# Four modulated transformer layers with mixed attention, convolution and gated feed-forward

A Trainium2 kernel in Tile, and a series of changes to it. Each change is traced through the code, then its result is given.

The kernel runs layer1 twice and layer2 twice, each a modulated norm, a mixing part with residual, a second norm and a gated feed-forward. Weights are taken in the order of `wlist`: `load_units` loads units ahead of use into raw tiles, and the layer weights are split by ScalarE and VectorE into float32r `hi` and `lo` halves, whose three products TensorE accumulates in PSUM. Each layer has a modulation tile `modT` of 48 columns: shift, scale and gate for each half, eight columns apiece. A column is written either by a matrix unit, where unit u gives columns 2u and 2u + 1 through `mod_calc`, called by the start block or by `fill`, or by a VectorE dot product in `dots` during an earlier ffn. All semaphores and slot releases are generated from the tile accesses as the code traces them, so a column must be written in the code ahead of the `norm` or `resid` that reads it.

## The inputs

The reference program's inputs, by name, type and shape:

~~~text
x: float32 [1, 256, 1024]
c: float32 [1, 1024]
ctx: float32 [1, 256, 1024]
c_ctx: float32 [1024]
w_mod: float32 [2, 1024, 6144]
b_mod: float32 [2, 6144]
norm1_g: float32 [2, 1024]
w_in: float32 [2, 1024, 2560]
ln_v_g: float32 [2, 256]
ln_v_b: float32 [2, 256]
w_s: float32 [2, 4, 128, 128]
b_s: float32 [2, 4, 128]
q_norm_g: float32 [2, 64]
k_norm_g: float32 [2, 64]
lam_q1: float32 [2, 64]
lam_k1: float32 [2, 64]
lam_q2: float32 [2, 64]
lam_k2: float32 [2, 64]
subln_g: float32 [2, 128]
conv_w: float32 [2, 31, 256]
conv_b: float32 [2, 256]
ln_c_g: float32 [2, 256]
ln_c_b: float32 [2, 256]
w_out: float32 [2, 1024, 1024]
norm2_g: float32 [2, 1024]
w_gate: float32 [2, 1024, 2816]
w_val: float32 [2, 1024, 2816]
ffn_conv_w: float32 [2, 3, 2816]
ffn_conv_b: float32 [2, 2816]
w_down: float32 [2, 2816, 1024]
c_2: float32 [1, 1024]
positions_2: int32 [1, 256]
ada_w_2: float32 [2, 1024, 6144]
ada_b_2: float32 [2, 6144]
norm1_g_2: float32 [2, 1024]
w_in_2: float32 [2, 1024, 6733]
b_in_2: float32 [2, 6733]
rel_bias_2: float32 [2, 5, 257]
w_branch_2: float32 [2, 1024, 1024]
w_out_2: float32 [2, 1024, 1024]
norm2_g_2: float32 [2, 1024]
w_ffn_in_2: float32 [2, 1024, 5632]
w_ffn_out_2: float32 [2, 2816, 1024]
final_g_2: float32 [1024]
~~~

## The kernel

This version passes the check below. Parts that the changes do not touch are left out, as marked.

~~~python
import math
from contextlib import ExitStack, contextmanager
import numpy as np
import concourse.bass as bass
import concourse.tile as tile
from concourse import mybir
F32 = mybir.dt.float32
F32R = mybir.dt.float32r
I32 = mybir.dt.int32
AF = mybir.ActivationFunctionType
ALU = mybir.AluOpType
AX = mybir.AxisListType
PSUM = bass.MemoryType.PSUM
D = 1024
NC = 8
DFF = 2816
EPS = 1e-6
NEG = -1e30
GELU_C = math.sqrt(2.0 / math.pi)
GROUPS = ((0, 8), (8, 8), (16, 6))
TMQ_W = (256, 256, 80, 256, 256, 256)
TMV_W = (256, 256, 256, 256)
# ... lines 23 to 38 left out
for _n, _w in (("b_mod", 48), ("n1", 8), ("n2", 8), ("bfm", 34)):
    CP2[_n] = (_o, _o + _w)
    _o += _w
CP2_N = _o
C0_N = 128 + 128 + 128 + 8
C1_N = 512 + 384
INV1 = np.asarray([1065353216, 1058010522, 1050798235, 1043732615, 1036831949, 1030116803, 1023510242, 1016180025,
                   1008981770, 1001931932, 995049015, 988353832, 981668463, 974350870, 967166815, 960132947],
                  np.uint32).view(np.float32)
INV2 = np.asarray([0x3F800000, 0x3E4693AF, 0x3D1A08C8, 0x3BEEF74E, 0x3AB95D22, 0x398FC8F8, 0x385F10C4, 0x372D07A7],
                  np.uint32).view(np.float32)
LATE_CONV = 600
ORDER = {0: "q0 k0 v0 q1 s k1 s v1 s c0 s c1 t s a0 s a1 f s g f f f s f f n f f".split(),
         1: "q0 k0 v0 q1 s k1 s v1 c0 s c1 t a0 a1 s g n".split()}
FILL_MIX, FILL_OUT, FILL_DOWN = 0, {("a", 0): 4, ("a", 1): 5, ("b", 0): 4, ("b", 1): 4}, 5
FILL_PAIR0 = (0, 1, 1, 1, 1, 0, 0, 0, 0, 0, 0)
DOTS = {("a", 0): [(("a", 1), f) for f in range(48)],
        ("a", 1): [(("b", 0), f) for f in range(30, 40)] + [(("b", 1), f) for f in range(10, 20)],
        ("b", 0): [(("b", 1), f) for f in range(20, 40)]}
WI = "q0 k0 v0 q1 k1 v1 c0 c1 a0 a1".split()
DOT_PAIR = {("a", 0): 5, ("a", 1): 2, ("b", 0): 2}
class Kern:
    def __init__(self, nc, tc, A, out, dbg=None):
        self.nc, self.tc, self.A, self.out = nc, tc, A, out
        self.dbg = dbg or {}
        self.uid = 0
    def nm(self, s):
        self.uid += 1
        return f"{s}_{self.uid}"
    def T(self, pool, shape, tag, dt=F32, bufs=None):
        kw = {} if bufs is None else {"bufs": bufs}
        return pool.tile(shape, dt, tag=tag, name=self.nm(tag), **kw)
    def P(self, tag):
        return self.ps[tag].tile([128, 512], F32, tag=tag, name=self.nm("ps" + tag))
    def probe(self, name, ap):
        if name in self.dbg:
            self.nc.sync.dma_start(self.dbg[name], ap)
    def act(self, out, in_, func, **kw):
        self.nc.scalar.activation(out, in_, func, **kw)
    def ts(self, out, in0, s1, s2=None, op0=ALU.mult, op1=None):
        if s2 is None:
            self.nc.vector.tensor_scalar(out, in0, s1, None, op0=op0)
        else:
            self.nc.vector.tensor_scalar(out, in0, s1, s2, op0=op0, op1=op1)
    def tt(self, out, a, b, op):
        self.nc.vector.tensor_tensor(out, a, b, op=op)
    def stt(self, out, in0, s, in1, op0, op1):
        self.nc.vector.scalar_tensor_tensor(out, in0, s, in1, op0=op0, op1=op1)
    def mm(self, out, lhsT, rhs, start, stop):
        self.nc.tensor.matmul(out, lhsT, rhs, start=start, stop=stop)
    def tr(self, out, in_):
        self.nc.tensor.transpose(out, in_, self.ident[:])
    @contextmanager
    def late(self, by):
        p = self.tc.cur_priority
        self.tc.cur_priority = p + by
        yield
        self.tc.cur_priority = p + (self.tc.cur_priority - p - by)
    def rsqrt(self, x, n, pool=False):
        y = self.T(self.small, [128, n], f"rs_y{n}")
        a = self.T(self.small, [128, n], f"rs_a{n}")
        t = self.T(self.small, [128, n], f"rs_t{n}")
        self.ts(y[:].bitcast(I32), x.bitcast(I32), -0.5, float(0x5F3759DF), ALU.mult, ALU.add)
        if pool:
            g = self.nc.gpsimd
            g.tensor_scalar(t[:], x, -0.5, None, op0=ALU.mult)
            for _ in range(3):
                g.tensor_tensor(a[:], y[:], y[:], op=ALU.mult)
                g.tensor_tensor(a[:], a[:], t[:], op=ALU.mult)
                g.tensor_scalar(a[:], a[:], 1.5, None, op0=ALU.add)
                g.tensor_tensor(y[:], y[:], a[:], op=ALU.mult)
            return y
        self.ts(t[:], x, -0.5)
        for _ in range(3):
            self.tt(a[:], y[:], y[:], ALU.mult)
            self.tt(a[:], a[:], t[:], ALU.mult)
            self.stt(y[:], a[:], 1.5, y[:], ALU.add, ALU.mult)
        return y
    def load_units(self, n):
        while self.loaded < min(n, self.wend):
            src, kc, w, kind = self.wlist[self.loaded]
            pieces, o = [], 0
            shapes = [(kc, 128)] * (w // 128) if kind == "c" else [(4, w)] * (kc // 4)
            for nk, nw in shapes:
                raw = self.T(self.rawp, [128, nk, nw], "raw")
# ... lines 124 to 126 left out
                if kind not in ("c", "k"):
                    pieces.append(raw)
                    continue
                hi = self.T(self.hlp, [128, nk, nw], "whi", F32R)
                lo = self.T(self.hlp, [128, nk, nw], "wlo", F32R)
                hv, lv = hi[:].rearrange("p k w -> p (k w)"), lo[:].rearrange("p k w -> p (k w)")
                self.act(hv, rv, AF.Copy)
                self.tt(lv, rv, hv.bitcast(F32), ALU.subtract)
                pieces.append((hi, lo))
            self.units.append((pieces, kc))
            self.loaded += 1
    def unit(self, mod=False):
        i = self.used
        assert (self.wlist[i][3] not in ("c", "k")) == mod, (i, self.wlist[i][3])
        self.load_units(i + 1 + self.ahead)
        self.used += 1
        u = self.units[i]
        self.units[i] = None
        return u
    def mm_fm(self, ps, unit, c0, rhs, kcs=None, parts=None, order=None, first=True, last=True):
        pieces, kc = unit
        hi, lo = pieces[c0 // 128]
        lst = []
        for k in range(kc):
            if kcs is not None and k not in kcs:
                continue
            rows = slice(0, 128) if parts is None or k not in parts else parts[k]
            lst.append((hi[rows, k, :], lo[rows, k, :], *rhs(k, rows)))
        if order is not None:
            lst = [lst[i] for i in order]
        n = len(lst)
        for i, (wh, wl, rh, rl) in enumerate(lst):
            self.mm(ps, wh, rh, first and i == 0, False)
            self.mm(ps, wh, rl, False, False)
            self.mm(ps, wl, rh, False, last and i == n - 1)
    def mm_tm(self, ps, unit, lhs):
        pieces, kc = unit
        for k in range(kc):
            hi, lo = pieces[k // 4]
            hh, hl = lhs(k)
            self.mm(ps, hh, hi[:, k % 4, :], k == 0, False)
            self.mm(ps, hl, hi[:, k % 4, :], False, False)
            self.mm(ps, hh, lo[:, k % 4, :], False, k == kc - 1)
    def mod_calc(self, key, u, halves, tag="md"):
        _, stat, modT, cp = self.mods[key]
        ps = self.P(tag)
# ... lines 173 to 183 left out
        self.tt(m, m, cp[0][:, b0:b0 + 2].unsqueeze(2).to_broadcast([128, 2, 2]), ALU.add)
    def dots(self, n):
        dotq, cond, pool = self.dot_of
        for _ in range(min(n, len(dotq))):
            key, f = dotq.pop(0)
            _, _, modT, cp = self.mods[key]
            w = self.T(pool, [128, D], "dw", bufs=2)
            self.nc.sync.dma_start(w[:], self.A["wmt"][2 * (key[0] == "b") + key[1] - 1, f])
            ss = (0, 1) if key[0] == "a" and f < 16 else (0,)
            for s in ss:
                j = w if s == ss[-1] else self.T(pool, [128, D], "dw", bufs=2)
                self.nc.vector.tensor_tensor_reduce(j[:], w[:], cond[2 if key[0] == "b" else s][:], 1.0, 0.0, ALU.mult,
                                                    ALU.add, accum_out=modT[:, f, s:s + 1])
            b = cp[0][:, cp[1] + f:cp[1] + f + 1]
            self.ts(modT[:, f, 0:len(ss)], modT[:, f, 0:len(ss)], b, op0=ALU.add)
    def fill(self, n):
        for _ in range(n):
            if self.used < len(self.wlist) and self.wlist[self.used][3] not in ("c", "k"):
                key, u = self.wlist[self.used][3]
                self.mod_calc(key, u, self.unit(mod=True)[0])
    def sq_add(self, s, c):
        x = self.x[s][:, c, :]
        if c == 0:
            self.acc[s] = self.T(self.tmp, [128, 256], "acc", bufs=2)
            self.act(self.acc[s][:], x, AF.Square)
        else:
            sq = self.T(self.tmp, [128, 256], "t1")
            self.act(sq[:], x, AF.Square)
            self.tt(self.acc[s][:], self.acc[s][:], sq[:], ALU.add)
    def norm_rb(self, s):
        acc = self.acc[s]
        ps = self.P("tp")
        for b in range(2):
            self.mm(ps[:, b:b + 1], acc[:, 128 * b:128 * b + 128], self.ones[:, 0:1], True, True)
        t = self.T(self.small, [128, 2], "nst")
        self.ts(t[:], ps[:, 0:2], 1.0 / D, EPS, ALU.mult, ALU.add)
        r = self.rsqrt(t[:], 2)
        dg = self.T(self.tmp, [128, 2, 128], "t1")
        for b in range(2):
            self.ts(dg[:, b, :], self.ident[:], r[:, b:b + 1])
        pb = self.P("tp")
        self.mm(pb[:, 0:256], self.ones[:], dg[:].rearrange("p b t -> p (b t)"), True, True)
        return pb
    def norm(self, streams, key, gcol, sh, sc, h, step=8):
        modT = self.mods[key][2]
        cp = self.mods[key][3][0]
        pbs = [self.rb.pop(s, None) or self.norm_rb(s) for s in streams]
        a = {s: self.T(self.small, [128, 8], "nA") for s in streams}
        for c in range(NC):
            for i, s in enumerate(streams):
                if c % step == 0:
                    self.stt(a[s][:, c:c + step], modT[:, 8 * sc + c:8 * sc + c + step, s], 1.0,
                             cp[:, gcol + c:gcol + c + step], ALU.add, ALU.mult)
                u = self.T(self.tmp, [128, 256], "t1")
                hi = h[:, c, 0, 256 * i:256 * i + 256]
                lo = h[:, c, 1, 256 * i:256 * i + 256]
                shc = modT[:, 8 * sh + c, s:s + 1]
                self.stt(u[:], self.x[s][:, c, :], a[s][:, c:c + 1], pbs[i][:, 0:256], ALU.mult, ALU.mult)
                self.act(hi, u[:], AF.Identity, bias=shc)
                self.stt(lo, u[:], shc, hi.bitcast(F32), ALU.add, ALU.subtract)
    def resid(self, ps, streams, key, g, m):
        modT = self.mods[key][2]
        for i, s in enumerate(streams):
            x = self.x[s][:, m, :]
            self.stt(x, ps[:, 256 * i:256 * i + 256], modT[:, 8 * g + m, s:s + 1], x, ALU.mult, ALU.add)
    def split(self, hi, lo, src, scale):
        self.act(hi, src, AF.Copy, scale=scale)
        self.stt(lo, src, scale, hi.bitcast(F32), ALU.mult, ALU.subtract)
    def layer1(self, l):
        nc, tc = self.nc, self.tc
        key = ("a", l)
        last = l == 1
        streams = (0,) if last else (0, 1)
        T = 256 * len(streams)
        lam_init = 0.8 - 0.6 * math.exp(-0.3 * l)
        cp = self.cp[key]
        W = lambda n: slice(*CP1[n])
        M = lambda n: slice(*CM1[n])
        h = self.T(self.hp, [128, 8, 2, 512], "h", F32R)
        self.norm((0, 1), key, CP1["n1"][0], 0, 1, h, step=2 if l == 0 else 8)
        if l == 0:
            self.probe("h0", h[:].bitcast(F32))
        with ExitStack() as es:
            mp = es.enter_context(tc.tile_pool(name=f"mix{l}", bufs=1))
            t2 = es.enter_context(tc.tile_pool(name=f"mixt{l}", bufs=1))
            w2 = lambda n=512: self.T(t2, [128, n], "w2", bufs=self.nw2)
            wE = lambda: self.T(t2, [128, 512], "wE", bufs=self.nwE)
            mixA = self.T(mp, [128, 2, 2, T], "mixA", F32R)
            mixB, mixC = {}, []
            cm = self.T(mp, [128, 256], "cm")
            nc.scalar.dma_start(cm[:], self.A["cm1"][l, :, 0:256])
            cma = self.T(mp, [128, CM1_N - 512], "cma")
            nc.scalar.dma_start(cma[:], self.A["cm1"][l, :, 512:CM1_N])
            MA = lambda n: slice(CM1[n][0] - 512, CM1[n][1] - 512)
# ... lines 278 to 283 left out
            self.act(lam[:, 2:4], lam[:, 0:2], AF.Exp)
            self.tt(lam[:, 0:1], lam[:, 2:3], lam[:, 3:4], ALU.subtract)
            self.ts(lam[:, 1:2], lam[:, 0:1], lam_init, -1.0, ALU.add, ALU.mult)
            gl = self.T(self.small, [128, 1], "gl")
# ... lines 288 to 308 left out
            def conv_in(c):
                u = self.unit()
                pa, pg = self.P("mm"), self.P("mm")
                self.mm_fm(pa[:, 0:T], u, 0, fm)
                self.mm_fm(pg[:, 0:T], u, 128, fm)
                th = w2()
                self.act(th[:, 0:T], pg[:, 0:T], AF.Tanh, scale=0.5)
                self.stt(cbuf[:, c, :, 15:271], th[:, 0:T].rearrange("p (s t) -> p s t", s=nS), 1.0,
                         pa[:, 0:T].rearrange("p (s t) -> p s t", s=nS), ALU.add, ALU.mult)
# ... lines 318 to 358 left out
            def vproj(u0):
                if not Vt:
                    Vt.append(self.T(mp, [128, 4, 512], "V"))
                V = Vt[0]
                u = self.unit()
                for pr in range(2):
                    ps = self.P("mm")
                    for b in range(2):
                        self.mm_tm(ps[:, 256 * b:256 * b + 256], u, tmb(2 * pr + b))
                    self.act(V[:, 2 * pr:2 * pr + 2, 256 * u0:256 * u0 + 256],
                             ps[:].rearrange("p (b d) -> p b d", b=2), AF.Copy)
            def attn(u0, qb):
# ... lines 371 to 375 left out
                V = Vt[0]
                for i in range(2):
                    hd = 2 * u0 + i
                    E = []
# ... lines 380 to 420 left out
            def gelu2(dst, ps):
                t = w2()
                th = w2()
                n = dst.shape[-1]
                self.act(t[:, 0:n], ps, AF.Square, scale=math.sqrt(0.044715))
                self.stt(t[:, 0:n], t[:, 0:n], 1.0, ps, ALU.add, ALU.mult)
                self.act(th[:, 0:n], t[:, 0:n], AF.Tanh, scale=GELU_C)
                self.stt(dst, th[:, 0:n], 1.0, ps, ALU.add, ALU.mult)
# ... lines 429 to 449 left out
            def gm_u():
                u2 = gm["u"] = self.T(mp, [128, 2, T], "u2")
                u = self.unit()
                for c in range(2):
                    ps = self.P("mm")
                    self.mm_fm(ps[:, 0:T], u, 128 * c, fm)
                    gelu2(u2[:, c, :], ps[:, 0:T])
# ... lines 457 to 481 left out
            def conv_taps():
                cy = self.T(mp, [128, 2, T], "cy")
                cyb.append(cy)
                for k in range(31):
                    for c in range(2):
                        yv = cy[:, c, :].rearrange("p (s t) -> p s t", s=nS)
                        iv = cbuf[:, c, :, k:k + 256]
                        if k == 0:
                            bias = cp[:, CP1["cb"][0] + c:CP1["cb"][0] + c + 1]
                            self.ts(yv, iv, cw[:, c, 0:1], bias, ALU.mult, ALU.add)
                        else:
                            self.stt(yv, iv, cw[:, c, k:k + 1], yv, ALU.mult, ALU.add)
            def conv_norm():
# ... lines 495 to 497 left out
                for pr in range(nS):
# ... lines 499 to 511 left out
                    for b in range(2):
                        self.ts(cn[:, 2 * pr + b, :], ps[:, 256 * b:256 * b + 256], mv[:, b, 0:1], r[:, b:b + 1],
                                ALU.subtract, ALU.mult)
                for c in range(2):
                    ps = self.P("tp")
# ... lines 517 to 522 left out
                    self.stt(z[:, 0:T], th[:, 0:T], 1.0, z[:, 0:T], ALU.add, ALU.mult)
                    self.split(mixC[0][:, c, 0, :], mixC[0][:, c, 1, :], z[:, 0:T], 0.5)
            todo = [(u0, qb) for u0 in range(2) for qb in range(2 * nS)]
            before = []
            def step():
                cur = attn(*todo.pop(0))
                if before:
                    attn_fin(*before.pop())
                before.append(cur)
            for w in ORDER[l]:
                if w[0] in "qk":
                    qk(w[0], int(w[1]), nS if w[0] == "q" else 2, qT if w[0] == "q" else kT)
                elif w[0] == "v":
                    vproj(int(w[1]))
                elif w[0] == "c":
                    conv_in(int(w[1]))
                elif w == "t":
                    with self.late(LATE_CONV):
                        conv_taps()
                elif w == "f":
                    self.fill(1)
                else:
                    {"s": step, "a0": gm_v, "a1": gm_u, "g": gate, "n": conv_norm}[w]()
            attn_fin(*before.pop())
            assert not todo
# ... lines 548 to 551 left out
            mk = {0: (mixA, 0), 1: (mixA, 1), 2: (mixB[0], 0), 3: (mixB[0], 1), 4: (mixB[1], 0), 5: (mixB[1], 1),
                  6: (mixC[0], 0), 7: (mixC[0], 1)}
            mx = lambda k, rows: tuple(mk[k][0][rows, mk[k][1], j, :] for j in range(2))
            for q in range(4):
                u = self.unit()
                for i in range(2):
                    m = 2 * q + i
                    ps = self.P("mm")
                    self.mm_fm(ps[:, 0:T], u, 128 * i, mx, order=(0, 1, 6, 7, 2, 3, 4, 5))
                    self.resid(ps, streams, key, 2, m)
                    for s in streams:
                        self.sq_add(s, m)
        self.fill(FILL_OUT[key])
        if l == 0:
            self.probe("xmid", self.x[0][:])
            self.probe("xcmid", self.x[1][:])
        self.ffn(key, streams, CP1["n2"][0], conv=True)
    def ffn(self, key, streams, gcol, conv):
        nc, tc = self.nc, self.tc
        nS = len(streams)
        T = 256 * nS
        cp = self.cp[key]
        h = self.T(self.hp, [128, 8, 2, T], "h", F32R)
        self.norm(streams, key, gcol, 3, 4, h)
        fm = lambda k, rows: (h[rows, k, 0, :], h[rows, k, 1, :])
        with ExitStack() as es:
            fp = es.enter_context(tc.tile_pool(name=self.nm("ffn"), bufs=1))
            w2 = lambda: self.T(fp, [128, T], "w2", bufs=self.nf2)
            hids = {}
            dotq = list(DOTS.get(key, ()))
            cond = {}
            self.dot_of = (dotq, cond, fp)
            def dot_prep():
                for i in sorted({2 if k[0] == "b" else i for k, _ in dotq for i in range(2)}):
                    cr = self.T(fp, [128, D], "dw", bufs=2)
                    ct = cond[i] = self.T(fp, [128, D], f"ct{i}")
                    nc.scalar.dma_start(cr[:], self.A["crep"][:, i, :])
                    self.act(ct[:], cr[:], AF.Tanh, scale=0.5)
                    self.stt(ct[:], ct[:], 1.0, cr[:], ALU.add, ALU.mult)
                    self.act(ct[:], ct[:], AF.Copy, scale=0.5)
            def pairs(g):
                c0, n = GROUPS[g]
                if nS == 2:
                    hid, p0 = self.T(fp, [128, n, 2, T], "hid", F32R, bufs=2), 0
                else:
                    hid, p0 = hids[0] if hids else self.T(fp, [128, 22, 2, T], "hid", F32R), c0
                hids[g] = hid
                for p in range(n // 2):
                    ug = self.unit()
                    pg = []
                    for i in range(2):
                        ps = self.P("mm")
                        self.mm_fm(ps[:, 0:T], ug, 128 * i, fm)
                        c = c0 + 2 * p + i
                        y, th = w2(), w2()
                        if conv:
                            o, b = CP1["fw"][0] + 3 * c, CP1["fb"][0] + c
                            self.act(y[:], ps[:, 0:T], AF.Identity, scale=cp[:, o + 1:o + 2], bias=cp[:, b:b + 1])
                            yv = y[:].rearrange("p (s t) -> p s t", s=nS)
                            pv = ps[:, 0:T].rearrange("p (s t) -> p s t", s=nS)
                            self.stt(yv[:, :, 1:256], pv[:, :, 0:255], cp[:, o:o + 1], yv[:, :, 1:256], ALU.mult, ALU.add)
                            self.stt(yv[:, :, 0:255], pv[:, :, 1:256], cp[:, o + 2:o + 3], yv[:, :, 0:255], ALU.mult, ALU.add)
                            self.act(th[:], y[:], AF.Tanh, scale=0.5)
                            self.stt(y[:], th[:], 1.0, y[:], ALU.add, ALU.mult)
                        else:
                            self.act(th[:], ps[:, 0:T], AF.Tanh, scale=0.5)
                            self.stt(y[:], th[:], 1.0, ps[:, 0:T], ALU.add, ALU.mult)
                        pg.append(y)
                    uv = self.unit()
                    for i in range(2):
                        ps = self.P("sc")
                        self.mm_fm(ps[:, 0:T], uv, 128 * i, fm)
                        y = pg[i]
                        self.tt(y[:], y[:], ps[:, 0:T], ALU.mult)
                        self.split(hid[:, p0 + 2 * p + i, 0, :], hid[:, p0 + 2 * p + i, 1, :], y[:], 0.5)
                    if key == ("a", 0):
                        self.fill(FILL_PAIR0[c0 // 2 + p])
                    if c0 // 2 + p == 0:
                        dot_prep()
                    else:
                        self.dots(DOT_PAIR.get(key, 0))
            def down(g):
                hid = hids[g]
                hd = lambda k, rows: (hid[rows, k, 0, :], hid[rows, k, 1, :])
                for q in range(4):
                    u = self.unit()
                    for i in range(2):
                        ps = self.P("mm")
                        self.mm_fm(ps[:, 0:T], u, 128 * i, hd)
                        self.resid(ps, streams, key, 5, 2 * q + i)
                        if g == 2:
                            for s in streams:
                                self.sq_add(s, 2 * q + i)
            def down_all():
                hid = hids[0]
                for q in range(4):
                    us = [self.unit() for _ in range(3)]
                    for i in range(2):
                        ps = self.P("mm")
                        for g in range(3):
                            c0 = GROUPS[g][0]
                            hd = lambda k, rows: (hid[rows, c0 + k, 0, :], hid[rows, c0 + k, 1, :])
                            self.mm_fm(ps[:, 0:T], us[g], 128 * i, hd, first=g == 0, last=g == 2)
                        self.resid(ps, streams, key, 5, 2 * q + i)
                        self.sq_add(0, 2 * q + i)
            if nS == 2:
                pairs(0)
                pairs(1)
                down(0)
                pairs(2)
                down(1)
                down(2)
            else:
                pairs(0)
                pairs(1)
                pairs(2)
                down_all()
            self.fill(FILL_DOWN)
            assert not dotq
    def layer2(self, l):
        nc, tc = self.nc, self.tc
        key = ("b", l)
        cp = self.cp[key]
        h = self.T(self.hp, [128, 8, 2, 256], "h", F32R)
        self.norm((0,), key, CP2["n1"][0], 0, 1, h)
        fm = lambda k, rows: (h[rows, k, 0, :], h[rows, k, 1, :])
        tmb = lambda b: (lambda k: (h[:, k, 0, 128 * b:128 * b + 128], h[:, k, 1, 128 * b:128 * b + 128]))
        with ExitStack() as es:
            mp = es.enter_context(tc.tile_pool(name=f"bm{l}", bufs=1))
            w2 = lambda: self.T(mp, [128, 512], "w2", bufs=self.nb2)
            tmq = self.T(mp, [128, 2, 1360], "tmq")
            tmv = self.T(mp, [128, 2, 1024], "tmv")
            bfm = self.T(mp, [128, 34], "bfm")
            self.ts(bfm[:, 0:5], cp[:, CP2["bfm"][0]:CP2["bfm"][0] + 5], 0.125)
            self.ts(bfm[:, 5:10], cp[:, CP2["bfm"][0] + 5:CP2["bfm"][0] + 10], 1.0)
            self.ts(bfm[:, 10:34], cp[:, CP2["bfm"][0] + 10:CP2["bfm"][0] + 34], 0.5)
            def tproj(dst, off, w, boff):
                br = self.T(mp, [128, 256], "br", bufs=2)
                nc.scalar.dma_start(br[:, 0:w], self.A["brow"][l, :, boff:boff + w])
                u = self.unit()
                ps = self.P("mm")
                for b in range(2):
                    self.mm_tm(ps[:, 256 * b:256 * b + w], u, tmb(b))
                self.tt(dst[:, :, off:off + w], ps[:].rearrange("p (b w) -> p b w", b=2)[:, :, 0:w],
                        br[:, 0:w].unsqueeze(1).to_broadcast([128, 2, w]), ALU.add)
# ... lines 697 to 700 left out
            def rope(v, H):
                cs = self.rope2[:, 0, :, :].unsqueeze(2).to_broadcast([128, 2, H, 8])
                sn = self.rope2[:, 1, :, :].unsqueeze(2).to_broadcast([128, 2, H, 8])
                x1, x2 = v[:, :, :, 0:8], v[:, :, :, 8:16]
                t = [w2()[:, 0:16 * H].rearrange("p (b h d) -> p b h d", b=2, d=8) for _ in range(4)]
                self.tt(t[0], x1, cs, ALU.mult)
                self.tt(t[1], x2, sn, ALU.mult)
                self.tt(t[2], x2, cs, ALU.mult)
                self.tt(t[3], x1, sn, ALU.mult)
                self.tt(x1, t[0], t[1], ALU.subtract)
                self.tt(x2, t[2], t[3], ALU.add)
            rope(tmq[:, :, 0:512].rearrange("p b (h d) -> p b h d", d=64), 8)
# ... lines 713 to 725 left out
            self.act(kiT, pt[:, 0:256], AF.Copy)
            def transp(dst, c0, n, src0, scale):
                pt = self.P("tp")
                for c in range(n):
                    for b in range(2):
                        self.tr(pt[:, 256 * c + 128 * b:256 * c + 128 * b + 128],
                                tmq[:, b, src0 + 128 * (c0 + c):src0 + 128 * (c0 + c) + 128])
                self.act(dst[:, c0:c0 + n, :], pt[:, 0:256 * n].rearrange("p (c t) -> p c t", c=n), AF.Copy, scale=scale)
            transp(qiT, 0, 2, 0, 1.0)
            transp(qiT, 2, 2, 0, 1.0)
# ... lines 736 to 796 left out
            U = self.c1[:, 0:512].rearrange("p (b t) -> p b t", b=2)
# ... lines 798 to 821 left out
            def pair(slot, heads):
# ... lines 823 to 829 left out
                for p in range(2):
# ... lines 831 to 854 left out
                    self.mm(pr[:, 128:256], v0, e[:, 128:256], True, False)
                    self.mm(pr[:, 128:256], v1, e[:, 256:384], False, True)
                self.act(ot[:, slot, 0, :], po[:, 0:256], AF.Copy)
                self.tt(ot[:, slot, 1, :], po[:, 0:256], ot[:, slot, 0, :].bitcast(F32), ALU.subtract)
            for c in range(3):
                pair(c, [(qaT[:, c, :], kaT[:, c, :], 64 * (2 * c + p), msk) for p in range(2)])
# ... lines 861 to 866 left out
            def dmask(hd):
                bl = w2()
                for b in range(2):
                    self.ts(bl[:, 128 * b:128 * b + 128], self.ones[:], nlf[:, b, hd:hd + 1])
                pF = self.P("tp")
                self.mm(pF[:, 0:256], bl[:, 0:128], U[:, 0, :], True, False)
                self.mm(pF[:, 0:256], bl[:, 128:256], U[:, 1, :], False, True)
                dm = self.T(mp, [128, 384], "dm", bufs=2)
                for t in range(2):
                    sl = slice(128 * t, 128 * t + 128 * (t + 1))
                    self.stt(dm[:, sl], pF[:, 0:128 * (t + 1)], Fq[:, t, hd:hd + 1], cmask[:, sl], ALU.add, ALU.add)
                return dm
            for c in range(2):
                pair(5 + c, [(qkT[:, 2 + c, :], qkT[:, 7 + c, :], 704 + 64 * (2 * c + p), dmask(2 * c + p)) for p in range(2)])
# ... lines 881 to 884 left out
            for q in range(12):
# ... lines 886 to 889 left out
                for i in range(2):
                    c = 2 * q + i
                    self.act(gt[:, c, :], ps[:, 256 * i:256 * i + 256], AF.Tanh, scale=0.5, bias=bfm[:, 10 + c:11 + c])
            self.fill(FILL_MIX)
            yt = self.T(self.hp, [128, 8, 2, 256], "h", F32R)
            of = lambda k, rows: (ot[rows, k, 0, :], ot[rows, k, 1, :])
            lo_, hi_ = {7: slice(0, 64)}, {7: slice(64, 128)}
            for q in range(4):
                u = self.unit()
                for i in range(2):
# ... lines 900 to 910 left out
                    self.stt(tb[:], gt[:, 16 + m, :], 1.0, pC[:, 0:256], ALU.add, ALU.mult)
                    self.tt(ta[:], ta[:], tb[:], ALU.add)
                    self.split(yt[:, m, 0, :], yt[:, m, 1, :], ta[:], 0.5)
            yf = lambda k, rows: (yt[rows, k, 0, :], yt[rows, k, 1, :])
            for q in range(4):
                u = self.unit()
                for i in range(2):
                    m = 2 * q + i
                    ps = self.P("mm")
                    self.mm_fm(ps[:, 0:256], u, 128 * i, yf)
                    self.resid(ps, (0,), key, 2, m)
                    self.sq_add(0, m)
        self.fill(FILL_OUT[key])
        if l == 0:
            self.probe("x2mid", self.x[0][:])
        self.ffn(key, (0,), CP2["n2"][0], conv=False)
    def rope_tables(self):
        nc = self.nc
        pos = self.T(self.cst, [128, 2], "pos", I32)
        nc.scalar.dma_start(pos[:], self.A["pos"])
        pf = self.T(self.cst, [128, 2], "posf")
        nc.vector.tensor_copy(pf[:], pos[:])
        ang = self.T(self.cst, [128, 2, 8], "ang")
        self.rope2 = self.T(self.cst, [128, 2, 2, 8], "rope2")
        for b in range(2):
# ... lines 936 to 938 left out
        MAGIC = 12582912.0
        self.ts(n[:], ang[:], 1.0 / (2 * math.pi))
        self.ts(n[:], n[:], MAGIC, op0=ALU.add)
        self.ts(n[:], n[:], -MAGIC, op0=ALU.add)
        c1 = 6.28125
        rem = 2 * math.pi - c1
        c2 = math.floor(rem * 2 ** 19) / 2 ** 19
        c3 = math.floor((rem - c2) * 2 ** 30) / 2 ** 30
        c4 = rem - c2 - c3
        rs = r[:, 1, :, :]
        self.stt(rs, n[:], -c1, ang[:], ALU.mult, ALU.add)
        for c in (c2, c3, c4):
            self.stt(rs, n[:], -c, rs, ALU.mult, ALU.add)
# ... lines 952 to 955 left out
        PI = 3.1415925
# ... lines 957 to 959 left out
    def run(self, upto=None):
        nc, tc, A = self.nc, self.tc, self.A
        with ExitStack() as es:
            pool = lambda n, **k: es.enter_context(tc.tile_pool(name=n, **k))
# ... lines 964 to 968 left out
            self.ps = {"mm": pool("psmm", bufs=2, space=PSUM), "sc": pool("pssc", bufs=2, space=PSUM),
                       "at": pool("psat", bufs=1, space=PSUM),
                       "tp": pool("pstp", bufs=2, space=PSUM), "md": pool("psmd", bufs=1, space=PSUM)}
            cst = self.cst
            c3 = self.T(cst, [128, 3, 8], "c3")
            nc.scalar.dma_start(c3[:], A["c3"])
            c0 = self.T(cst, [128, C0_N], "c0")
            nc.scalar.dma_start(c0[:], A["c0"])
            b1 = es.enter_context(ExitStack())
            xcp = b1.enter_context(tc.tile_pool(name="xcp", bufs=1))
            self.x = [self.T(p, [128, 8, 256], "x") for p in (self.xp, xcp)]
            for s in range(2):
                nc.scalar.dma_start(self.x[s][:], A["xs"][s])
            self.ident = c0[:, 0:128]
            self.rope1 = c0[:, 128:384]
            self.inv2 = c0[:, 384:392]
            self.ones = self.T(cst, [128, 128], "ones")
            nc.vector.memset(self.ones[:], 1.0)
# ... lines 987 to 1002 left out
            modq = [((b, l), u) for b in "ab" for l in range(2) for u in range(24) if ((b, l), 2 * u) not in dotted][8:]
            def md(n):
                for _ in range(min(n, len(modq))):
                    (b, l), u = modq.pop(0)
                    self.wlist.append((A["wm1" if b == "a" else "wm2"][l, u], 8, 256, ((b, l), u)))
            def wt(src, kind="c", kc=8, w=256):
                self.wlist.append((src, kc, w, kind))
            self.wlist, self.units, self.loaded, self.used = [], [], 0, 0
            def ffn_units(b, l):
                g, v, d0, d1 = A[f"fg{b}"][l], A[f"fv{b}"][l], A[f"fd{b}"][l], A[f"fe{b}"][l]
                def prs(gi):
                    for p in range(GROUPS[gi][0] // 2, (GROUPS[gi][0] + GROUPS[gi][1]) // 2):
                        wt(g[p])
                        wt(v[p])
                        if (b, l) == ("a", 0):
                            md(FILL_PAIR0[p])
                def dn(gi):
                    for q in range(4):
                        wt(d0[gi, q]) if gi < 2 else wt(d1[q], kc=6)
                if (b, l) == ("a", 0):
                    prs(0), prs(1), dn(0), prs(2), dn(1), dn(2)
                else:
                    prs(0), prs(1), prs(2)
                    for q in range(4):
                        wt(d0[0, q]), wt(d0[1, q]), wt(d1[q], kc=6)
                md(FILL_DOWN)
            marks = []
            for l in range(2):
                for w in ORDER[l]:
                    if w in WI:
                        wt(A["wi1"][l, WI.index(w)], "c" if w in ("c0", "c1", "a1") else "k")
                    elif w == "f":
                        md(1)
                for q in range(4):
                    wt(A["wo1"][l, q])
                md(FILL_OUT[("a", l)])
                ffn_units("a", l)
                marks.append(len(self.wlist))
            for l in range(2):
# ... lines 1042 to 1045 left out
                for q in range(17):
                    wt(A["wf2"][l, q])
                md(FILL_MIX)
                for q in range(4):
                    wt(A["wb2"][l, q])
                for q in range(4):
                    wt(A["wo2"][l, q])
                md(FILL_OUT[("b", l)])
                ffn_units("b", l)
                marks.append(len(self.wlist))
            assert not modq
            nc.scalar.dma_start(self.cp[("a", 1)][:], A["cp1"][1])
            self.acc, self.rb = [None, None], {}
            with tc.tile_pool(name="start", bufs=8) as sp:
                order = (0, 4, 1, 5, 2, 6, 3, 7)
                for i, u in enumerate(order):
                    raw = self.T(sp, [128, 8, 256], "sraw")
                    nc.sync.dma_start(raw[:].rearrange("p k w -> p (k w)"), A["wm1"][0, u])
                    self.mod_calc(("a", 0), u, (raw[:, 0:4, :], raw[:, 4:8, :]), ("md", "mm", "sc")[i % 3])
                for s in range(2):
                    for c in range(NC):
# ... lines 1067 to 1069 left out
            ring = lambda n, b: tc.tile_pool(name=n, bufs=b, side="right")
            self.hp = b1.enter_context(tc.tile_pool(name="hp1", bufs=1))
# ... lines 1072 to 1074 left out
            for l in range(2):
# ... lines 1076 to 1078 left out
                self.mods[("b", l)] = (A["wm2"][l], st2, mt, (cp, 0))
            with ring("raw0", 3) as self.rawp, ring("hl0", 4) as self.hlp:
                self.ahead, self.wend = 1, marks[0]
                self.layer1(0)
            self.probe("x0", self.x[0][:])
            self.probe("xc0", self.x[1][:])
            if upto == "L0":
                return
            cst = self.cst = pool("cst2", bufs=1, side="right")
            self.c1 = self.T(cst, [128, C1_N], "c1")
            nc.scalar.dma_start(self.c1[:], A["c1"])
            fg = self.T(cst, [128, 8], "fg")
            nc.scalar.dma_start(fg[:], A["fg"])
# ... lines 1092 to 1111 left out
def _fm(v):
    v = np.asarray(v)
    return np.ascontiguousarray(np.moveaxis(v.reshape(v.shape[:-1] + (-1, 128)), -1, 0))
def _units(w, kind="c"):
    K, N = w.shape
    if kind == "k":
        u = w.reshape(K // 128, 128, N // 256, 256).transpose(2, 1, 0, 3)
    else:
        u = w.reshape(K // 128, 128, N // 256, 2, 128).transpose(2, 1, 3, 0, 4)
    return np.ascontiguousarray(u.reshape(N // 256, 128, (K // 128) * 256))
def _rep(v):
    v = np.asarray(v).reshape(-1)
    return np.broadcast_to(v, (128, v.size))
def layout(I):
    f32 = np.float32
    A = {}
# ... lines 1128 to 1137 left out
    U = (t[:, None] <= t[None, :]).astype(f32).reshape(2, 128, 256).transpose(1, 0, 2).reshape(128, 512)
# ... lines 1139 to 1150 left out
    for l in range(2):
# ... lines 1152 to 1154 left out
        cp.append(np.concatenate([_fm(I["b_mod"][l]), _fm(I["norm1_g"][l]), _fm(I["norm2_g"][l]), cw, _fm(I["conv_b"][l]),
                                  _fm(I["ln_c_g"][l]), _fm(I["ln_c_b"][l]), _fm(I["subln_g"][l]), _fm(I["ln_v_g"][l]),
                                  _fm(I["ln_v_b"][l]), np.tile(qg[perm], 2)[:, None], np.tile(kg[perm], 2)[:, None], fw,
# ... lines 1158 to 1168 left out
    Q, K, V = 512 + qk, 1024 + qk, seg(1536, 512)
# ... lines 1170 to 1176 left out
    def ffn(b, wg, wv, wd):
        A["fg" + b] = np.stack([_units(wg[l]) for l in range(2)])
        A["fv" + b] = np.stack([_units(wv[l]) for l in range(2)])
        A["fd" + b] = np.stack([np.stack([_units(wd[l][1024 * g:1024 * g + 1024]) for g in range(2)]) for l in range(2)])
        A["fe" + b] = np.stack([_units(wd[l][2048:]) for l in range(2)])
# ... lines 1182 to 1214 left out
def kernel(**inputs):
# ... lines 1216 to 1221 left out
    A = {n: nc.dram_tensor(f"in_{n}", a.shape, _mybir.dt.from_np(a.dtype), kind="ExternalInput").ap()
         for n, a in arrays.items()}
    out = nc.dram_tensor("out", (8, 128, 256), F32, kind="ExternalOutput").ap()
# ... lines 1225 to 1230 left out
~~~

## The check

Each version is built for the chip and then run in the instruction-level simulator with its race detector on. The run must end, and the outputs must be finite and agree with the reference within bounds. A version can fail by a data race (a PSUM bank conflict among them), a semaphore race, a deadlock, NaN or inf, wrong values, a read of memory that it has not written, or a refusal by the build. The simulator fills memory that was never written with NaN and refuses most reads of bytes that still belong to an earlier tile. Tile gives a tile its slot at its first write; tiles of one tag take their slots in the order in which the code first writes them, while other ready work may be reordered; a deadlock over slots is found when the kernel is built.

## Change 1, to the kernel above

~~~diff
--- before.py
+++ after.py
@@ -48,15 +48,15 @@
 INV2 = np.asarray([0x3F800000, 0x3E4693AF, 0x3D1A08C8, 0x3BEEF74E, 0x3AB95D22, 0x398FC8F8, 0x385F10C4, 0x372D07A7],
                   np.uint32).view(np.float32)
 LATE_CONV = 600
-ORDER = {0: "q0 k0 v0 q1 s k1 s v1 s c0 s c1 t s a0 s a1 f s g f f f s f f n f f".split(),
+ORDER = {0: "q0 k0 v0 q1 s k1 s v1 s c0 s c1 t s a0 s a1 f s g f f f s f f n f f f f f f".split(),
          1: "q0 k0 v0 q1 s k1 s v1 c0 s c1 t a0 a1 s g n".split()}
-FILL_MIX, FILL_OUT, FILL_DOWN = 0, {("a", 0): 4, ("a", 1): 5, ("b", 0): 4, ("b", 1): 4}, 5
-FILL_PAIR0 = (0, 1, 1, 1, 1, 0, 0, 0, 0, 0, 0)
+FILL_MIX, FILL_OUT, FILL_DOWN = 0, {("a", 0): 2, ("a", 1): 2, ("b", 0): 2, ("b", 1): 2}, 2
+FILL_PAIR0 = (0, 1, 1, 0, 0, 0, 0, 0, 0, 0, 0)
 DOTS = {("a", 0): [(("a", 1), f) for f in range(48)],
-        ("a", 1): [(("b", 0), f) for f in range(30, 40)] + [(("b", 1), f) for f in range(10, 20)],
-        ("b", 0): [(("b", 1), f) for f in range(20, 40)]}
+        ("a", 1): [(("b", 0), f) for f in range(12, 44)],
+        ("b", 0): [(("b", 1), f) for f in range(4, 44)]}
 WI = "q0 k0 v0 q1 k1 v1 c0 c1 a0 a1".split()
-DOT_PAIR = {("a", 0): 5, ("a", 1): 2, ("b", 0): 2}
+DOT_PAIR = {("a", 0): 5, ("a", 1): 4, ("b", 0): 4}
 class Kern:
     def __init__(self, nc, tc, A, out, dbg=None):
         self.nc, self.tc, self.A, self.out = nc, tc, A, out
@@ -77,13 +77,12 @@
         self.nc.scalar.activation(out, in_, func, **kw)
     def ts(self, out, in0, s1, s2=None, op0=ALU.mult, op1=None):
         if s2 is None:
-            self.nc.vector.tensor_scalar(out, in0, s1, None, op0=op0)
-        else:
-            self.nc.vector.tensor_scalar(out, in0, s1, s2, op0=op0, op1=op1)
+            return self.nc.vector.tensor_scalar(out, in0, s1, None, op0=op0)
+        return self.nc.vector.tensor_scalar(out, in0, s1, s2, op0=op0, op1=op1)
     def tt(self, out, a, b, op):
-        self.nc.vector.tensor_tensor(out, a, b, op=op)
+        return self.nc.vector.tensor_tensor(out, a, b, op=op)
     def stt(self, out, in0, s, in1, op0, op1):
-        self.nc.vector.scalar_tensor_tensor(out, in0, s, in1, op0=op0, op1=op1)
+        return self.nc.vector.scalar_tensor_tensor(out, in0, s, in1, op0=op0, op1=op1)
     def mm(self, out, lhsT, rhs, start, stop):
         self.nc.tensor.matmul(out, lhsT, rhs, start=start, stop=stop)
     def tr(self, out, in_):
@@ -220,7 +219,7 @@
         r = self.rsqrt(t[:], 2)
         dg = self.T(self.tmp, [128, 2, 128], "t1")
         for b in range(2):
-            self.ts(dg[:, b, :], self.ident[:], r[:, b:b + 1])
+            self.chain = self.ts(dg[:, b, :], self.ident[:], r[:, b:b + 1])
         pb = self.P("tp")
         self.mm(pb[:, 0:256], self.ones[:], dg[:].rearrange("p b t -> p (b t)"), True, True)
         return pb
@@ -240,7 +239,7 @@
                 shc = modT[:, 8 * sh + c, s:s + 1]
                 self.stt(u[:], self.x[s][:, c, :], a[s][:, c:c + 1], pbs[i][:, 0:256], ALU.mult, ALU.mult)
                 self.act(hi, u[:], AF.Identity, bias=shc)
-                self.stt(lo, u[:], shc, hi.bitcast(F32), ALU.add, ALU.subtract)
+                self.normed = self.stt(lo, u[:], shc, hi.bitcast(F32), ALU.add, ALU.subtract)
     def resid(self, ps, streams, key, g, m):
         modT = self.mods[key][2]
         for i, s in enumerate(streams):
@@ -261,6 +260,9 @@
         M = lambda n: slice(*CM1[n])
         h = self.T(self.hp, [128, 8, 2, 512], "h", F32R)
         self.norm((0, 1), key, CP1["n1"][0], 0, 1, h, step=2 if l == 0 else 8)
+        if l:
+            with tc.issue_after(self.chain.ins):
+                self.fill(FILL_DOWN)
         if l == 0:
             self.probe("h0", h[:].bitcast(F32))
         with ExitStack() as es:
@@ -561,7 +563,6 @@
                     self.resid(ps, streams, key, 2, m)
                     for s in streams:
                         self.sq_add(s, m)
-        self.fill(FILL_OUT[key])
         if l == 0:
             self.probe("xmid", self.x[0][:])
             self.probe("xcmid", self.x[1][:])
@@ -573,6 +574,8 @@
         cp = self.cp[key]
         h = self.T(self.hp, [128, 8, 2, T], "h", F32R)
         self.norm(streams, key, gcol, 3, 4, h)
+        with self.tc.issue_after(self.chain.ins):
+            self.fill(FILL_OUT[key])
         fm = lambda k, rows: (h[rows, k, 0, :], h[rows, k, 1, :])
         with ExitStack() as es:
             fp = es.enter_context(tc.tile_pool(name=self.nm("ffn"), bufs=1))
@@ -626,10 +629,11 @@
                         self.split(hid[:, p0 + 2 * p + i, 0, :], hid[:, p0 + 2 * p + i, 1, :], y[:], 0.5)
                     if key == ("a", 0):
                         self.fill(FILL_PAIR0[c0 // 2 + p])
-                    if c0 // 2 + p == 0:
-                        dot_prep()
-                    else:
-                        self.dots(DOT_PAIR.get(key, 0))
+                    with tc.issue_after(self.normed.ins):
+                        if c0 // 2 + p == 0:
+                            dot_prep()
+                        else:
+                            self.dots(DOT_PAIR.get(key, 0))
             def down(g):
                 hid = hids[g]
                 hd = lambda k, rows: (hid[rows, k, 0, :], hid[rows, k, 1, :])
@@ -666,7 +670,6 @@
                 pairs(1)
                 pairs(2)
                 down_all()
-            self.fill(FILL_DOWN)
             assert not dotq
     def layer2(self, l):
         nc, tc = self.nc, self.tc
@@ -674,6 +677,8 @@
         cp = self.cp[key]
         h = self.T(self.hp, [128, 8, 2, 256], "h", F32R)
         self.norm((0,), key, CP2["n1"][0], 0, 1, h)
+        with tc.issue_after(self.chain.ins):
+            self.fill(FILL_DOWN)
         fm = lambda k, rows: (h[rows, k, 0, :], h[rows, k, 1, :])
         tmb = lambda b: (lambda k: (h[:, k, 0, 128 * b:128 * b + 128], h[:, k, 1, 128 * b:128 * b + 128]))
         with ExitStack() as es:
@@ -920,7 +925,6 @@
                     self.mm_fm(ps[:, 0:256], u, 128 * i, yf)
                     self.resid(ps, (0,), key, 2, m)
                     self.sq_add(0, m)
-        self.fill(FILL_OUT[key])
         if l == 0:
             self.probe("x2mid", self.x[0][:])
         self.ffn(key, (0,), CP2["n2"][0], conv=False)
@@ -1025,7 +1029,8 @@
                     prs(0), prs(1), prs(2)
                     for q in range(4):
                         wt(d0[0, q]), wt(d0[1, q]), wt(d1[q], kc=6)
-                md(FILL_DOWN)
+                if (b, l) != ("b", 1):
+                    md(FILL_DOWN)
             marks = []
             for l in range(2):
                 for w in ORDER[l]:
~~~

This change rebalances fills and dots, moves the FILL_OUT and FILL_DOWN fills behind the next norm, and orders fills and dots after recorded Vector instructions with issue_after. Two things are to be checked: whether a modulation unit loaded ahead into the raw0 ring is consumed while that ring is open, and whether every modT column that norm reads in ffn and layer2 is written before that read.

`marks[0]` counts the two FILL_DOWN units of ("a", 0), and with `self.ahead` at 1 the last `down(2)` unit loads the first of them into raw0. Its fill now stands in layer1 at l = 1, after the `with` block, but a tile's release depends on all its accessors, so the bytes hold.

DOTS covers ("b", 0) columns 12 to 43, so modq holds 16 units of ("a", 0), then ("b", 0) from unit 0 up. Twelve `f` fills write ("a", 0) columns 16 to 39 before its ffn norm reads 24 to 39. Layer ("a", 0) takes 18 units, FILL_OUT of ("a", 1) takes 2 and 3 of ("b", 0), and its FILL_DOWN 4 and 5, columns 8 to 11.

In layer2 that fill now follows norm, whose first stt reads modT columns 8 to 15 in one slice. Dots wrote 12 to 15 and nothing wrote 8 to 11. Columns 0 to 3 of ("b", 1) are also read early, but one layer later.

Verdict: it reads memory that it has not written, or goes out of bounds.

Result: the version read memory that it had not written, or went out of bounds.

~~~text
RuntimeError: Attempt to read data for sbuf tensor modb0_68_353 (id: 61) accessed memory that's partially uninitialized
~~~

## Change 2, to the kernel above

~~~diff
--- before.py
+++ after.py
@@ -48,15 +48,15 @@
 INV2 = np.asarray([0x3F800000, 0x3E4693AF, 0x3D1A08C8, 0x3BEEF74E, 0x3AB95D22, 0x398FC8F8, 0x385F10C4, 0x372D07A7],
                   np.uint32).view(np.float32)
 LATE_CONV = 600
-ORDER = {0: "q0 k0 v0 q1 s k1 s v1 s c0 s c1 t s a0 s a1 f s g f f f s f f n f f".split(),
+ORDER = {0: "q0 k0 v0 q1 s k1 s v1 s c0 s c1 t s a0 s a1 f s g f f f s f f n f f f f".split(),
          1: "q0 k0 v0 q1 s k1 s v1 c0 s c1 t a0 a1 s g n".split()}
-FILL_MIX, FILL_OUT, FILL_DOWN = 0, {("a", 0): 4, ("a", 1): 5, ("b", 0): 4, ("b", 1): 4}, 5
+FILL_MIX, FILL_OUT, FILL_DOWN = 0, {("a", 0): 2, ("a", 1): 2, ("b", 0): 2, ("b", 1): 2}, 2
 FILL_PAIR0 = (0, 1, 1, 1, 1, 0, 0, 0, 0, 0, 0)
 DOTS = {("a", 0): [(("a", 1), f) for f in range(48)],
-        ("a", 1): [(("b", 0), f) for f in range(30, 40)] + [(("b", 1), f) for f in range(10, 20)],
-        ("b", 0): [(("b", 1), f) for f in range(20, 40)]}
+        ("a", 1): [(("b", 0), f) for f in range(12, 44)],
+        ("b", 0): [(("b", 1), f) for f in range(4, 44)]}
 WI = "q0 k0 v0 q1 k1 v1 c0 c1 a0 a1".split()
-DOT_PAIR = {("a", 0): 5, ("a", 1): 2, ("b", 0): 2}
+DOT_PAIR = {("a", 0): 5, ("a", 1): 4, ("b", 0): 4}
 class Kern:
     def __init__(self, nc, tc, A, out, dbg=None):
         self.nc, self.tc, self.A, self.out = nc, tc, A, out
~~~

This change moves modulation columns of ("b", 0) and ("b", 1) from matrix units to dots, and redistributes the remaining units over ORDER, FILL_OUT and FILL_DOWN. Two things are to be checked: whether each modT column, from units or dots, is written before the norm or resid that reads it, and whether DOT_PAIR empties dotq and the md calls empty modq by their asserts.

modq holds 16 units of ("a", 0), eight of ("b", 0) (0 to 5, 22, 23) and four of ("b", 1) (0, 1, 22, 23). Ten `f` fills write ("a", 0) columns 16 to 35 and FILL_OUT 36 to 39, ahead of the ffn norm's 24 to 39; FILL_PAIR0 writes 40 to 47 ahead of `down(0)`.

The next six units write ("b", 0) columns 0 to 11 and the ("a", 1) dots 12 to 43 before layer2's norm reads 0 to 15. FILL_OUT of ("b", 0) writes 44 to 47 ahead of `down_all`. For ("b", 1) the dots write 4 to 43, FILL_DOWN of ("b", 0) 0 to 3, and its own FILL_OUT 44 to 47, each before its reader.

An ffn has 11 pairs and the first calls `dot_prep`, so `dots` runs ten times: 50 for 48 columns, 40 for 32, 40 for 40. The md calls offer 18 + 4 + 4 + 4 = 30 places for 28 units. Both asserts hold.

Verdict: it passes the check.

Result: the version passed the check.

## Change 3, on top of change 2

This one passes the check and is taken as given; a later change starts from it.

~~~diff
--- before.py
+++ after.py
@@ -77,13 +77,12 @@
         self.nc.scalar.activation(out, in_, func, **kw)
     def ts(self, out, in0, s1, s2=None, op0=ALU.mult, op1=None):
         if s2 is None:
-            self.nc.vector.tensor_scalar(out, in0, s1, None, op0=op0)
-        else:
-            self.nc.vector.tensor_scalar(out, in0, s1, s2, op0=op0, op1=op1)
+            return self.nc.vector.tensor_scalar(out, in0, s1, None, op0=op0)
+        return self.nc.vector.tensor_scalar(out, in0, s1, s2, op0=op0, op1=op1)
     def tt(self, out, a, b, op):
-        self.nc.vector.tensor_tensor(out, a, b, op=op)
+        return self.nc.vector.tensor_tensor(out, a, b, op=op)
     def stt(self, out, in0, s, in1, op0, op1):
-        self.nc.vector.scalar_tensor_tensor(out, in0, s, in1, op0=op0, op1=op1)
+        return self.nc.vector.scalar_tensor_tensor(out, in0, s, in1, op0=op0, op1=op1)
     def mm(self, out, lhsT, rhs, start, stop):
         self.nc.tensor.matmul(out, lhsT, rhs, start=start, stop=stop)
     def tr(self, out, in_):
@@ -220,7 +219,7 @@
         r = self.rsqrt(t[:], 2)
         dg = self.T(self.tmp, [128, 2, 128], "t1")
         for b in range(2):
-            self.ts(dg[:, b, :], self.ident[:], r[:, b:b + 1])
+            self.chain = self.ts(dg[:, b, :], self.ident[:], r[:, b:b + 1])
         pb = self.P("tp")
         self.mm(pb[:, 0:256], self.ones[:], dg[:].rearrange("p b t -> p (b t)"), True, True)
         return pb
@@ -240,7 +239,7 @@
                 shc = modT[:, 8 * sh + c, s:s + 1]
                 self.stt(u[:], self.x[s][:, c, :], a[s][:, c:c + 1], pbs[i][:, 0:256], ALU.mult, ALU.mult)
                 self.act(hi, u[:], AF.Identity, bias=shc)
-                self.stt(lo, u[:], shc, hi.bitcast(F32), ALU.add, ALU.subtract)
+                self.normed = self.stt(lo, u[:], shc, hi.bitcast(F32), ALU.add, ALU.subtract)
     def resid(self, ps, streams, key, g, m):
         modT = self.mods[key][2]
         for i, s in enumerate(streams):
~~~

## Change 4, on top of change 2

~~~diff
--- before.py
+++ after.py
@@ -53,10 +53,10 @@
 FILL_MIX, FILL_OUT, FILL_DOWN = 0, {("a", 0): 2, ("a", 1): 2, ("b", 0): 2, ("b", 1): 2}, 2
 FILL_PAIR0 = (0, 1, 1, 1, 1, 0, 0, 0, 0, 0, 0)
 DOTS = {("a", 0): [(("a", 1), f) for f in range(48)],
-        ("a", 1): [(("b", 0), f) for f in range(12, 44)],
+        ("a", 1): [(("b", 0), f) for f in range(12, 42)],
         ("b", 0): [(("b", 1), f) for f in range(4, 44)]}
 WI = "q0 k0 v0 q1 k1 v1 c0 c1 a0 a1".split()
-DOT_PAIR = {("a", 0): 5, ("a", 1): 4, ("b", 0): 4}
+DOT_PAIR = {("a", 0): 5, ("a", 1): 3, ("b", 0): 4}
 class Kern:
     def __init__(self, nc, tc, A, out, dbg=None):
         self.nc, self.tc, self.A, self.out = nc, tc, A, out
~~~

This change ends the ("b", 0) dots at column 41 instead of 43, lowers the DOT_PAIR of ("a", 1), whose ffn runs them, from 4 to 3, and so returns one unit to modq. Two things are to be checked: whether the dots calls of the ("a", 1) ffn still empty dotq, and whether the shifted fill order writes every ("b", 0) and ("b", 1) modT column before norm or resid reads it.

The ("a", 1) list now holds columns 12 to 41, 30 entries. Its ffn runs 11 pairs; the first calls `dot_prep` and the other ten call `self.dots(DOT_PAIR.get(key, 0))` with 3. That makes 10 × 3 = 30 pops, so `assert not dotq` holds.

Unit 21 (columns 42 and 43) returns, so modq holds 16 units of ("a", 0), nine of ("b", 0) (0 to 5, 21 to 23) and four of ("b", 1). In the unchanged fill places, ("a", 0) ends with ("b", 0) units 0 and 1, ("a", 1) takes 2 to 5, FILL_OUT of ("b", 0) takes 21 and 22, and unit 23 slips to its FILL_DOWN.

`self.fill(FILL_DOWN)` stands after `down_all()`, where q = 3, i = 0 calls `resid` with g = 5, m = 6. It reads `modT[:, 8 * g + m, s:s + 1]`, column 46, before unit 23 writes it. Unit 1 of ("b", 1) slips behind the next layer2's norm as well, but that read comes later.

Verdict: it reads memory that it has not written, or goes out of bounds.

Result: the version read memory that it had not written, or went out of bounds.

~~~text
RuntimeError: Attempt to read data for sbuf tensor modb0_68_353 (id: 61) accessed memory that's uninitialized
~~~

## Change 5, on top of change 3

~~~diff
--- before.py
+++ after.py
@@ -260,6 +260,9 @@
         M = lambda n: slice(*CM1[n])
         h = self.T(self.hp, [128, 8, 2, 512], "h", F32R)
         self.norm((0, 1), key, CP1["n1"][0], 0, 1, h, step=2 if l == 0 else 8)
+        if l:
+            with tc.issue_after(self.chain.ins):
+                self.fill(FILL_DOWN)
         if l == 0:
             self.probe("h0", h[:].bitcast(F32))
         with ExitStack() as es:
@@ -560,7 +563,6 @@
                     self.resid(ps, streams, key, 2, m)
                     for s in streams:
                         self.sq_add(s, m)
-        self.fill(FILL_OUT[key])
         if l == 0:
             self.probe("xmid", self.x[0][:])
             self.probe("xcmid", self.x[1][:])
@@ -572,6 +574,8 @@
         cp = self.cp[key]
         h = self.T(self.hp, [128, 8, 2, T], "h", F32R)
         self.norm(streams, key, gcol, 3, 4, h)
+        with self.tc.issue_after(self.chain.ins):
+            self.fill(FILL_OUT[key])
         fm = lambda k, rows: (h[rows, k, 0, :], h[rows, k, 1, :])
         with ExitStack() as es:
             fp = es.enter_context(tc.tile_pool(name=self.nm("ffn"), bufs=1))
@@ -625,10 +629,11 @@
                         self.split(hid[:, p0 + 2 * p + i, 0, :], hid[:, p0 + 2 * p + i, 1, :], y[:], 0.5)
                     if key == ("a", 0):
                         self.fill(FILL_PAIR0[c0 // 2 + p])
-                    if c0 // 2 + p == 0:
-                        dot_prep()
-                    else:
-                        self.dots(DOT_PAIR.get(key, 0))
+                    with tc.issue_after(self.normed.ins):
+                        if c0 // 2 + p == 0:
+                            dot_prep()
+                        else:
+                            self.dots(DOT_PAIR.get(key, 0))
             def down(g):
                 hid = hids[g]
                 hd = lambda k, rows: (hid[rows, k, 0, :], hid[rows, k, 1, :])
@@ -665,7 +670,6 @@
                 pairs(1)
                 pairs(2)
                 down_all()
-            self.fill(FILL_DOWN)
             assert not dotq
     def layer2(self, l):
         nc, tc = self.nc, self.tc
@@ -673,6 +677,8 @@
         cp = self.cp[key]
         h = self.T(self.hp, [128, 8, 2, 256], "h", F32R)
         self.norm((0,), key, CP2["n1"][0], 0, 1, h)
+        with tc.issue_after(self.chain.ins):
+            self.fill(FILL_DOWN)
         fm = lambda k, rows: (h[rows, k, 0, :], h[rows, k, 1, :])
         tmb = lambda b: (lambda k: (h[:, k, 0, 128 * b:128 * b + 128], h[:, k, 1, 128 * b:128 * b + 128]))
         with ExitStack() as es:
@@ -919,7 +925,6 @@
                     self.mm_fm(ps[:, 0:256], u, 128 * i, yf)
                     self.resid(ps, (0,), key, 2, m)
                     self.sq_add(0, m)
-        self.fill(FILL_OUT[key])
         if l == 0:
             self.probe("x2mid", self.x[0][:])
         self.ffn(key, (0,), CP2["n2"][0], conv=False)
@@ -1024,7 +1029,8 @@
                     prs(0), prs(1), prs(2)
                     for q in range(4):
                         wt(d0[0, q]), wt(d0[1, q]), wt(d1[q], kc=6)
-                md(FILL_DOWN)
+                if (b, l) != ("b", 1):
+                    md(FILL_DOWN)
             marks = []
             for l in range(2):
                 for w in ORDER[l]:
~~~

This change moves the FILL_OUT and FILL_DOWN fills behind the following norm, wraps them and the dots in issue_after, and drops the last layer's md(FILL_DOWN). Two things are to be checked: whether every modT column that norm reads in ffn and layer2 is written before the moved fill, and whether a unit loaded ahead into the raw0 ring is consumed before that ring closes.

The start block writes ("a", 0) columns 0 to 15 and the ten `f` fills 16 to 35; units 18 and 19, columns 36 to 39, belong to FILL_OUT. The version it starts from filled them in layer1, ahead of its `self.ffn` call. Here the fill follows `self.norm(streams, key, gcol, 3, 4, h)` in ffn, whose first stt reads `modT[:, 8 * sc + c:8 * sc + c + step, s]` with sc = 4, c = 0 and step 8: columns 32 to 39, the last four not yet written.

Moving FILL_DOWN does the same to ("b", 0) columns 8 to 11, read by layer2's norm, but the ffn of ("a", 0) runs first.

At raw0, `marks[0]` includes the two FILL_DOWN units of ("a", 0). With `self.ahead` at 1 the last `down(2)` unit loads the first of them, and its fill now runs in layer1 at l = 1, after the `with` block. A tile's release depends on all its accessors, so those bytes hold; the norm's read of columns 36 to 39 decides.

Verdict: it reads memory that it has not written, or goes out of bounds.

Result: the version read memory that it had not written, or went out of bounds.

~~~text
RuntimeError: Attempt to read data for sbuf tensor moda0_10_108 (id: 15) accessed memory that's partially uninitialized
~~~
